# A change to a kernel

A Trainium2 kernel in raw Bass. Each change is traced through the code before it is run; then its result is given, and at the end why.

## The inputs

From the reference program:

~~~python
D_MODEL = 1024
BATCH = 1
SEQ = 2048
DEPTH = 1
GRID_W = 64
Q_BLOCK = 128
ROPE_THETA = 10000.0
EPS = 1e-6
D_MIX = D_MODEL
A_HEAD_DIM = 64
A_WIDTH = D_MIX // 2
A_HEADS = A_WIDTH // A_HEAD_DIM
A_KV_HEADS = 2
B_WIDTH = D_MIX - A_WIDTH
B_V_HEAD_DIM = 128
B_HEADS = B_WIDTH // B_V_HEAD_DIM
B_NOPE_DIM = 64
B_ROPE_DIM = 32
B_QK_DIM = B_NOPE_DIM + B_ROPE_DIM
B_Q_RANK = 384
B_KV_RANK = 256
_SIZES = (
    A_WIDTH,
    A_KV_HEADS * A_HEAD_DIM,
    A_KV_HEADS * A_HEAD_DIM,
    A_WIDTH,
    B_Q_RANK,
    B_KV_RANK,
    B_ROPE_DIM,
    B_WIDTH,
)
N_IN = int(sum(_SIZES))
_SPLITS = tuple(int(v) for v in np.cumsum(_SIZES)[:-1])
kernel_name = "hybrid_gqa_mla_parallel_groups"
_drawn_inputs = setup_inputs
def setup_inputs(seed: int = 0) -> dict:
    key = jax.random.key(seed)
    ks = jax.random.split(key, 16)
    f32 = jnp.float32
    def w(k, shape, fan_in):
        return jax.random.normal(k, shape, f32) * (fan_in ** -0.5)
    def gain(k, shape):
        return 1.0 + 0.02 * jax.random.normal(k, shape, f32)
    return {
        "x": jax.random.normal(ks[0], (BATCH, SEQ, D_MODEL), f32),
        "norm_in": gain(ks[1], (DEPTH, D_MODEL)),
        "w_in": w(ks[2], (DEPTH, D_MODEL, N_IN), D_MODEL),
        "a_q_norm": gain(ks[3], (DEPTH, A_HEAD_DIM)),
        "a_k_norm": gain(ks[4], (DEPTH, A_HEAD_DIM)),
        "b_cq_norm": gain(ks[5], (DEPTH, B_Q_RANK)),
        "b_ckv_norm": gain(ks[6], (DEPTH, B_KV_RANK)),
        "w_uq": w(ks[7], (DEPTH, B_Q_RANK, B_HEADS * B_QK_DIM), B_Q_RANK),
        "w_ukv": w(ks[8], (DEPTH, B_KV_RANK, B_HEADS * (B_NOPE_DIM + B_V_HEAD_DIM)), B_KV_RANK),
        "b_q_norm": gain(ks[9], (DEPTH, B_QK_DIM)),
        "b_k_norm": gain(ks[10], (DEPTH, B_QK_DIM)),
        "w_out": w(ks[11], (DEPTH, D_MIX, D_MODEL), D_MIX),
    }
def setup_inputs(seed=0):
    import zlib
    import numpy as np
    out = dict(_drawn_inputs(seed))
    spreads = {}
    factors = {'norm_in': 8.0,
     'a_q_norm': 8.0,
     'a_k_norm': 8.0,
     'b_cq_norm': 8.0,
     'b_ckv_norm': 8.0,
     'b_q_norm': 8.0,
     'b_k_norm': 8.0}
    for name, (base, spread) in spreads.items():
        noise = np.random.default_rng([zlib.crc32(name.encode()), seed]).standard_normal(out[name].shape)
        drawn = base * np.exp(spread * noise) if base else spread * noise
        out[name] = __import__('jax').numpy.asarray(drawn.astype(out[name].dtype))
    for name, factor in factors.items():
        out[name] = (out[name] * factor).astype(out[name].dtype)
    return out
~~~

## The kernel

This version passes the check below. Parts that the changes do not touch are left out, as marked.

~~~python
from contextlib import ExitStack
import numpy as np
import concourse.bass as bass
from concourse import mybir
F32 = mybir.dt.float32
F16 = mybir.dt.float16
ALU = mybir.AluOpType
ACT = mybir.ActivationFunctionType
AX = mybir.AxisListType.X
P = 128
SEQ, D = 2048, 1024
EPS = 1e-6
GRID_W, THETA = 64, 10000.0
HA, GA, DA = 8, 2, 64
HB, NOPE, ROPE, DVB = 4, 64, 32, 128
# ... lines 16 to 18 left out
KT = D // P
TILES = SEQ // P
PAIRS = TILES // 2
QB = 512
NQ = SEQ // QB
QT = QB // P
CAK, CBQ, CBK, NZ = 512, 640, 1024, 1408
NCH = 5 + 2 * HB
NZP = NCH * P
ZST = 8 * 16
KST = 6 * 16
ONE = 64.0
PROJ = {"cq": (1280, 384), "ckv": (1664, 288), "aq": (0, 512), "akv": (512, 256), "ag": (768, 512), "bg": (1952, 512)}
PORDER = ["cq", "ckv", "aq", "akv", "ag", "bg"]
def rope_tables():
    rows = SEQ // GRID_W
# ... lines 35 to 37 left out
    for dim in (DA, ROPE):
        half = dim // 2
# ... lines 40 to 44 left out
class Early:
    def __init__(self, region):
        part = lambda n, w: region[:, n:n + w]
        self.raw = region.bitcast(F32).rearrange("p (s c) -> p s c", s=2)
        self.ka_hl = [part(g * SEQ, SEQ) for g in range(GA)]
        self.ka_up = [part((GA + g) * SEQ, SEQ) for g in range(GA)]
        self.qa_hh = [part(2 * GA * SEQ + g * QB, QB) for g in range(GA)]
        self.qa_ml = [part(2 * GA * SEQ + (GA + g) * QB, QB) for g in range(GA)]
WS = 64.0
class Output:
    def __init__(self, nc, ctx, region, kept):
        sb = lambda n, s, d=F32: ctx.enter_context(nc.sbuf_tensor("out_" + n, s, d))
        sem = lambda n: ctx.enter_context(nc.semaphore("out_" + n))
        self.w_raw = sb("w_raw", [P, KT, D])
        half = lambda n: kept[:, n:n + 4 * D].rearrange("p (k c) -> p k c", k=KT)
        rows = lambda n: kept[:, n:n + 2 * D].bitcast(F32)
# ... lines 61 to 65 left out
        part = lambda n, w: region[:, n:n + w]
# ... lines 67 to 83 left out
    eng.dma_start(o.gt[:, h, :], G[t]).then_inc(o.s_g[h], 16)
def load_y(eng, o, t, h, YA, YB):
    for g in range(GA):
# ... lines 87 to 93 stand in the diff
        sem = lambda n: ctx.enter_context(nc.semaphore("hand_" + n))
        self.kept = sb("kept", [P, 2 * NCH * 2 * P + 2 * NZP + 2 * NZ], F16)
        kept, n = self.kept, 2 * NCH * 2 * P
        self.zT = kept[:, 0:n].rearrange("p (c t) -> p c t", t=2 * P)
        self.zh = kept[:, n:n + NZP]
        self.zl = kept[:, n + NZP:n + 2 * NZP]
        self.R1 = kept[:, n + 2 * NZP:].bitcast(F32)
        self.part = sb("part", [P, 3, 2 * QSTEPS])
        self.rowmax = sb("rowmax", [P, QT])
        self.mpair = sb("mpair", [P, 3, 2, QT], F16)
# ... lines 104 to 109 stand in the diff
        self.s_vst = sem("v_stored")
        self.s_gst = sem("gate_stored")
        self.s_q0 = sem("first_q_loaded")
        self.s_kst = sem("k_kept")
        self.s_mx = sem("max_pair")
        self.s_red = sem("max_pair_reduced")
        self.s_md = sem("max_chain")
        self.s_mr = [sem(f"max_rows{p}") for p in range(3)]
def head_columns(z):
    return z[:, CBQ:].rearrange("p (h d) -> p h d", d=P)[:, :, 0:DB]
# ... lines 120 to 143 stand in the diff
        ps = lambda n, s, d=F32: ctx.enter_context(nc.psum_tensor("p1_" + n, s, d))
        sem = lambda n: ctx.enter_context(nc.semaphore("p1_" + n))
        w_hi = sb("w_hi", [P, KT, NIN], F16)
        w_lo = sb("w_lo", [P, KT, NIN], F16)
        w_raw = early.raw
# ... lines 149 to 171 left out
        R = [sb("R0", [P, NZ]), hand.R1]
# ... lines 173 to 175 left out
        zh, zl, zT = hand.zh, hand.zl, hand.zT
        zk = eye32[:, :].bitcast(F16)
# ... lines 178 to 216 left out
        s_zh = hand.s_zh
        s_zl = hand.s_zl
        s_zth = hand.s_zth
        s_ztl = hand.s_ztl
        s_zst = hand.s_zst
# ... lines 222 to 228 left out
        s_kst = hand.s_kst
        s_fill = sem("constant_rows_filled")
        s_ksq = sem("last_k_squared")
        s_ksum = sem("last_k_sums")
        s_kdev = sem("last_k_deviations")
        s_kc = sem("last_k_chain")
# ... lines 235 to 240 stand in the diff
                (T14, "cq"), (T14, "ckv"), (T14, "aq"), (T14, "akv"), (T13, "bg"), (T14, "uq"), (T14, "ukv0"), (T14, "ukv1"),
                (T15, "cq"), (T15, "ckv"), (T15, "akv"), (T15, "aq"), (T14, "ag"), (T15, "uq"), (T15, "ukv0"), (T15, "ukv1"),
                (T14, "bg"), (T15, "ag"), (T15, "bg")]
        FIRST = [(0, "cq"), (0, "ckv"), (1, "cq"), (1, "ckv"), (0, "aq"), (1, "aq"), (0, "akv"), (0, "uq"), (0, "ukv0"), (0, "ukv1"),
                 (1, "akv"), (0, "ag"), (0, "bg"), (1, "uq"), (1, "ukv0"), (1, "ukv1"), (1, "ag"), (1, "bg")]
        def turn(t, name):
            if early_x(t):
                return FIRST.index((t, name))
            if isinstance(t, int) and t >= T13:
                return T13 * 9 + TAIL.index((t, name))
            return t * 9 + ORDER[name]
        def bank(t, name):
            return turn(t, name) % 3 if isinstance(t, int) else ORDER[name] % 3
# ... lines 254 to 258 left out
        for name in WORDER:
            if name in PROJ:
                c0, w = PROJ[name]
# ... lines 262 to 277 left out
        def half(n, b):
# ... lines 279 to 288 left out
        def keep_k(eng, pr, sem_k):
            for g in range(GA):
                rows = slice(64 * g, 64 * g + 64)
                for c, dsts in ((4, (early.ka_hl[g][0:64, :], early.ka_up[g][64:128, :])), (NCH + 4, (early.ka_hl[g][64:128, :],))):
                    for dst in dsts:
                        eng.dma_start(dst.rearrange("r (pr t) -> r pr t", pr=PAIRS)[:, pr, :], zT[rows, c, :]).then_inc(sem_k, 16)
        block = ctx.enter_context(nc.Block())
        @block.sync
        def _(sp):
# ... lines 298 to 304 left out
            def load_w(n):
# ... lines 306 to 310 left out
                for b in range(2):
                    sp.dma_start(raw[:, half(n, b), :], src[:, half(n, b), :]).then_inc(s_w[slots[n]][b], 16)
# ... lines 313 to 319 left out
            def first_pair():
# ... lines 321 to 349 left out
                turn_z(0)
                store_g(1)
            def tile(i, h, last):
# ... lines 353 to 356 left out
                if t + 1 < TILES:
                    sp.wait_ge(s_rc, t * RC)
                    load_trig(t + 1)
                turn_latents(t)
                if t + 3 < TILES:
# ... lines 362 to 368 stand in the diff
                    store_z(i - 1)
                if t == 6:
                    sp.wait_ge(s_zst, 2 * ZST)
                    first_q()
# ... lines 373 to 392 stand in the diff
                    sp.wait_ge(s_proj, turn(t - 1, "ukv1") + 1)
                sp.dma_start_transpose(latT[:, 0:5, :], lat_hi[:, :]).then_inc(s_lth, 16)
                sp.wait_ge(s_dlat, t * 2 + 2)
                sp.dma_start_transpose(latT[:, 5:10, :], lat_lo[:, :]).then_inc(s_ltl, 16)
            def turn_z(t):
                h, pr = t % 2, t // 2
                cols = slice(P * h, P * h + P)
                if t == 0:
                    sp.wait_ge(s_ones, 4)
                elif h == 0:
                    sp.wait_ge(s_zst, pr * ZST)
                    sp.wait_ge(s_kst, pr * KST)
                sp.wait_ge(s_zh, t + 1)
                sp.dma_start_transpose(zT[:, 0:NCH, cols], zh[:, :]).then_inc(s_zth, 16)
                sp.wait_ge(s_zl, t + 1)
                sp.dma_start_transpose(zT[:, NCH:, cols], zl[:, :]).then_inc(s_ztl, 16)
            def store_g(t):
                sp.wait_ge(s_ring, turn(t, "bg") + 1)
                sp.dma_start(G[t], g32[:, :]).then_inc(s_gst, 16)
            def first_q():
                for g in range(GA):
                    for s, dsts in ((0, (early.qa_hh[g][0:64, :], early.qa_hh[g][64:128, :])), (1, (early.qa_ml[g][64:128, :],))):
# ... lines 415 to 417 left out
            def store_z(pr):
                keep_k(sp, pr, s_kst)
                for s in range(2):
                    for h2 in range(2):
                        rows = slice(64 * h2, 64 * h2 + 64)
                        sp.dma_start(QA[s].rearrange("(c h) pr r t -> h pr r c t", h=2)[h2, pr],
                                     zT[rows, NCH * s:NCH * s + 4, :]).then_inc(s_zst, 16)
                    sp.dma_start(QBd[s].rearrange("h pr r t -> pr r h t")[pr],
                                 zT[0:DB, NCH * s + 5:NCH * s + 9, :]).then_inc(s_zst, 16)
                    sp.dma_start(KBd[s].rearrange("h pr r t -> pr r h t")[pr],
                                 zT[0:DB, NCH * s + 9:NCH * s + 13, :]).then_inc(s_zst, 16)
# ... lines 429 to 439 stand in the diff
            eng.wait_ge(s_rs, t * 16 - 16)
            if t > 3:
                eng.wait_ge(s_xs, t - 1)
            eng.dma_start(rsb[:, t % 2, :], RS[t].partition_broadcast(P)).then_inc(s_rsb[t % 2], 16)
        @block.gpsimd
        def _(pool):
            pool.memset(va[:, :, 2 * DA:2 * DA + 1], 1.0).then_inc(s_ones, 1)
            pool.memset(vb[:, :, 2 * DVB:2 * DVB + 1], 1.0).then_inc(s_ones, 1)
            for z in (zh, zl):
                pool.memset(z[:, CBQ:].rearrange("p (h d) -> p h d", d=P)[:, :, DB:], 0.0).then_inc(s_ones, 1)
# ... lines 450 to 452 left out
            for g in range(GA):
                pool.memset(early.ka_up[g][0:64, :], ONE).then_inc(s_fill, 1)
                pool.memset(early.qa_ml[g][0:64, :], 0.0).then_inc(s_fill, 1)
# ... lines 456 to 458 left out
        def _(act):
# ... lines 460 to 467 left out
            def x_hi(t, h):
                act.wait_ge(s_xs, t + 1)
                if not early_x(t):
                    act.wait_ge(s_proj, turn(t - 2, "bg") + 1)
                act.activation(xT[:, h, 0], xcol[:, :, :], ACT.Copy).then_inc(s_xh, 1)
# ... lines 473 to 477 left out
            def z_hi(t, h):
                act.wait_ge(s_rc, t * RC + RC)
                if not zero(t):
                    act.wait_ge(s_zth, t * 16)
                act.activation(zh[:, 0:CBQ], R[h][:, 0:CBQ], ACT.Copy)
                act.activation(head_columns(zh), head_rows(R[h][:, :]), ACT.Copy).then_inc(s_zh, 1)
# ... lines 484 to 489 left out
            def split_hi(n, b):
                raw, src, gain, hi, lo = pieces[n]
                act.wait_ge(s_w[slots[n]][b], turns[n] * 16 + 16)
                for k in range(depth[n])[half(n, b)]:
                    act.activation(hi[:, k, :], raw[:, k, :], ACT.Copy, scale=gain[:, k:k + 1]).then_inc(s_whi, 1)
# ... lines 495 to 511 left out
            def latent_hi(t, h):
# ... lines 513 to 517 left out
                act.activation(lat_hi[:, RQ:], ckv32[:, h, 0:RKV], ACT.Copy, scale=ls[:, 5:6]).then_inc(s_lat, 1)
# ... lines 519 to 532 left out
            def heads_sq(t, h):
# ... lines 534 to 536 left out
                if isinstance(t, int) and t == T15:
                    act.activation(sq[:, 0:CAK], R[h][:, 0:CAK], ACT.Square)
                    act.activation(sq[:, CBQ:], R[h][:, CBQ:], ACT.Square).then_inc(s_sq, 1)
                else:
                    act.activation(sq[:, :], R[h][:, :], ACT.Square).then_inc(s_sq, 1)
            def last_k_sq():
                act.wait_ge(s_ring, turn(T15, "akv") + 1)
                act.activation(ksq, R[1][:, CAK:CBQ], ACT.Square).then_inc(s_ksq, 1)
# ... lines 545 to 547 left out
            def last_k_hi():
                act.wait_ge(s_kc, RC)
                act.activation(zk[:, 0:P], R[1][:, CAK:CBQ], ACT.Copy).then_inc(s_kh, 1)
            def v_hi(t):
# ... lines 552 to 556 left out
                act.activation(vb[:, :, DVB:2 * DVB], vb32[:, :, :], ACT.Copy).then_inc(s_vhi, 1)
# ... lines 558 to 649 left out
        def _(dve):
# ... lines 651 to 653 left out
            def x_scale(t, h):
                dve.wait_ge(s_xc, t * 16 + 16)
                if early_x(t):
                    dve.wait_ge(s_rsp, t + 1)
                    rows = rsp[:, t, :]
                else:
                    dve.wait_ge(s_rsb[h], (t - h) * 8)
                    rows = rsb[:, h, :]
                dve.tensor_tensor(xcol[:, :, :], xcol[:, :, :], rows.unsqueeze(1).to_broadcast([P, KT, P]), ALU.mult).then_inc(s_xs, 1)
            def x_lo(t, h):
                dve.wait_ge(s_xh, t + 1)
                dve.tensor_tensor(xT[:, h, 1], xcol[:, :, :], xT[:, h, 0], ALU.subtract).then_inc(s_xt, 1)
            def z_lo(t, h):
                dve.wait_ge(s_zh, t + 1)
                if not zero(t):
# ... lines 669 to 674 stand in the diff
                    dve.wait_ge(s_whi, rows_before[n] + k + 1)
                    dve.scalar_tensor_tensor(out=lo[:, k, :], in0=raw[:, k, :], scalar=gain[:, k:k + 1],
                                             in1=hi[:, k, :], op0=ALU.mult, op1=ALU.subtract).then_inc(s_wlo, 1)
# ... lines 678 to 684 left out
            def latent_lo(t, h):
# ... lines 686 to 690 left out
                dve.scalar_tensor_tensor(out=lat_lo[:, 0:RQ], in0=cq32[:, h, :], scalar=ls[:, 4:5], in1=lat_hi[:, 0:RQ],
                                         op0=ALU.mult, op1=ALU.subtract)
                dve.scalar_tensor_tensor(out=lat_lo[:, RQ:], in0=ckv32[:, h, 0:RKV], scalar=ls[:, 5:6], in1=lat_hi[:, RQ:],
                                         op0=ALU.mult, op1=ALU.subtract).then_inc(s_dlat, 1)
            def heads_sum(t):
# ... lines 696 to 698 left out
                na = 8 if isinstance(t, int) and t == T15 else 10
                dve.tensor_reduce(rstat[:, 0, 0:na], sq[:, 0:na * DA].rearrange("p (h d) -> p h d", d=DA), AX, ALU.add).then_inc(s_hsum, 1)
                dve.tensor_reduce(rstat[:, 0, 10:18], sq[:, CBQ:].rearrange("p (h d) -> p h d", d=DB), AX, ALU.add).then_inc(s_hsum, 1)
            def v_lo(t):
# ... lines 703 to 709 stand in the diff
                refine(((0, na, DA), (10, 18, DB)), s_rc, t * RC)
                ra = Rh[:, 0:na * DA].rearrange("p (h d) -> p h d", d=DA)
# ... lines 712 to 717 stand in the diff
                if na == 8:
                    dve.tensor_tensor(Rh[:, 0:CAK], Rh[:, 0:CAK], gains[:, 0:CAK], ALU.mult)
                    dve.tensor_tensor(Rh[:, CBQ:], Rh[:, CBQ:], gains[:, CBQ:], ALU.mult).then_inc(s_rc, 1)
                else:
                    dve.tensor_tensor(Rh[:, :], Rh[:, :], gains[:, :], ALU.mult).then_inc(s_rc, 1)
# ... lines 723 to 768 left out
            def rotate_add(parts):
                for r, t2, nh, c0, w in parts:
                    last_op = dve.tensor_tensor(r, r, t2, ALU.add)
                return last_op
            def rotate_heads(t, h, n_max=()):
                parts, tr = rotation(t, h), trg[:, h, :]
                dve.wait_ge(s_rc, t * RC + 6)
                dve.wait_ge(s_trig[h], (t - h) * 8 + 16)
                if n_max:
                    first_reduce(dve, hand, n_max[0])
                rotate_cross(parts, tr).then_inc(s_rc, 1)
                if n_max:
                    first_reduce(dve, hand, n_max[1])
                dve.wait_ge(s_rc, t * RC + 7)
# ... lines 783 to 792 stand in the diff
            def last_k_sum():
                dve.wait_ge(s_ksq, 1)
                dve.tensor_reduce(rstat[:, 0, 8:10], ksq.rearrange("p (h d) -> p h d", d=DA), AX, ALU.add).then_inc(s_ksum, 1)
            def last_k_chain():
                rk = R[1][:, CAK:CBQ].rearrange("p (h d) -> p h d", d=DA)
                parts, tr = ((rk, T2[:, CAK:CBQ].rearrange("p (h d) -> p h d", d=DA), GA, 0, 64),), trg[:, 1, :]
# ... lines 799 to 802 left out
                dve.tensor_tensor(R[1][:, CAK:CBQ], R[1][:, CAK:CBQ], gains[:, CAK:CBQ], ALU.mult).then_inc(s_kc, 1)
                dve.wait_ge(s_kc, 6)
                dve.wait_ge(s_trig[1], (T15 - 1) * 8 + 16)
# ... lines 806 to 808 left out
                dve.wait_ge(s_kc, 8)
                rotate_add(parts).then_inc(s_kc, 1)
            def last_k_lo():
# ... lines 812 to 818 stand in the diff
                dve.wait_ge(hand.s_md, 2)
                dve.scalar_tensor_tensor(out=hand.mpair[:, 0, 1, :], in0=hand.rowmax[:, :], scalar=-1.0 / ONE,
                                         in1=hand.mpair[:, 0, 0, :], op0=ALU.mult, op1=ALU.subtract).then_inc(hand.s_md, 1)
            def first_pair():
# ... lines 823 to 853 left out
                rotate_heads(0, 0)
                heads_sum(1)
                v_lo(1)
                z_lo(0, 0)
                heads_chain(1, 1)
            def tile(i, h, last):
# ... lines 860 to 864 left out
                x_scale(t + 1, 1 - h)
                latent_rstd(t, h)
                latent_lo(t, h)
# ... lines 868 to 875 stand in the diff
                    scale_heads(t, h)
                else:
                    heads_chain(t, h)
            def last_pair(h):
                t = T14 + h
                latent_rstd(t, h)
                if h == 0:
                    x_scale(T15, 1)
                rotate_heads(t - 1, 1 - h)
                latent_lo(t, h)
                if h == 0:
                    z_lo(T13, 1)
# ... lines 888 to 908 stand in the diff
                for k, terms in enumerate(steps):
                    if new:
                        weights(piece, k)
# ... lines 912 to 926 stand in the diff
            def up(t, new):
                pe.wait_ge(s_lth, t * 16 + 16)
                pe.wait_ge(s_ltl, t * 16 + 16)
                steps = [[(latT[:, k, :], uq_hi[:, k, :]), (latT[:, k, :], uq_lo[:, k, :]), (latT[:, 5 + k, :], uq_hi[:, k, :])]
                         for k in range(3)]
                project(t, "uq", 384, "uq", steps, new)
                for n in range(2):
                    cols = slice(384 * n, 384 * n + 384)
                    steps = [[(latT[:, 3 + k, :], ukv_hi[:, k, cols]), (latT[:, 3 + k, :], ukv_lo[:, k, cols]),
                              (latT[:, 8 + k, :], ukv_hi[:, k, cols])] for k in range(2)]
                    project(t, f"ukv{n}", 384, "ukv", steps, new)
            def first_pair():
# ... lines 939 to 948 left out
                proj_in(1, 1, "aq", False)
                proj_in(0, 0, "akv", True)
                up(0, True)
                proj_in(1, 1, "akv", False)
                proj_in(0, 0, "ag", True)
                proj_in(0, 0, "bg", True)
                up(1, False)
                proj_in(1, 1, "ag", False)
                proj_in(1, 1, "bg", False)
            def tile(i, h, last):
                t = i * 2 + h
                pe.wait_ge(s_xt, t + 1)
                if last:
                    last_pair(h)
                    return
# ... lines 964 to 975 stand in the diff
            def last_pair(h):
                t = T14 + h
                proj_in(t, h, "cq", False)
                proj_in(t, h, "ckv", False)
                if h == 0:
                    proj_in(T14, 0, "aq", False)
                    proj_in(T14, 0, "akv", False)
                    proj_in(T13, 1, "bg", False)
                else:
                    proj_in(T15, 1, "akv", False)
                    proj_in(T15, 1, "aq", False)
                    proj_in(T14, 0, "ag", False)
# ... lines 988 to 997 stand in the diff
    return isinstance(t, int) and t < 2
def phase2(nc, early, hand, o, QA, QBd, KBd, VA, VB, YA, YB, G, w_out):
    STEPS = 8
    HALF = 3 * STEPS
    N = SEQ // QB * HB
    N32, NP = 4, 12
    MPAIRS = 8
    LEAD = 11
# ... lines 1006 to 1009 left out
    KW = 2 * QB
    with ExitStack() as ctx:
        sb = lambda n, s, d=F32: ctx.enter_context(nc.sbuf_tensor("p2_" + n, s, d))
        ps = lambda n, s, d=F32: ctx.enter_context(nc.psum_tensor("p2_" + n, s, d))
        sem = lambda n: ctx.enter_context(nc.semaphore("p2_" + n))
        ka_hl, ka_up = early.ka_hl, early.ka_up
        qa_hh, qa_ml = early.qa_hh, early.qa_ml
# ... lines 1017 to 1029 left out
        part, rowmax, mpair, mx = hand.part, hand.rowmax, hand.mpair, hand.mx
# ... lines 1031 to 1043 left out
        s_mx, s_red, s_md, s_mr = hand.s_mx, hand.s_red, hand.s_md, hand.s_mr
# ... lines 1045 to 1083 left out
        def _(sp):
# ... lines 1085 to 1097 left out
            def load_kb(h):
                for dst, s, r0, r1 in ((kb_1[0:96, :], 0, 0, 96), (kb_1[96:128, :], 1, 0, 32),
# ... lines 1100 to 1102 left out
                    sp.dma_start(dst.rearrange("r (pr t) -> r pr t", pr=PAIRS), src).then_inc(s_kb, 16)
# ... lines 1104 to 1117 left out
            def max_rows(i, pos):
# ... lines 1119 to 1121 left out
                if i > 0:
                    sp.wait_ge(s_st, (i - 1) * HALF + (pos + 1) * STEPS)
                for dst, r0 in ((qa_ml[g], 0),) if kind == "a" else ((qb_3, 32), (qb_3, 96)):
# ... lines 1125 to 1151 stand in the diff
                max_rows(i, 1)
                if i == 0:
                    sp.wait_ge(hand.s_zst, PAIRS * ZST)
# ... lines 1155 to 1160 left out
                if not more:
                    sp.wait_ge(s_yst, i * 48 - 48)
                    sp.wait_ge(hand.s_gst, TILES * 16)
# ... lines 1164 to 1172 left out
                if more:
                    sp.wait_ge(s_mx, i * HALF + HALF)
# ... lines 1175 to 1193 left out
        def _(pool):
# ... lines 1195 to 1210 left out
            def lo(i, s, first):
# ... lines 1212 to 1215 left out
                pool.tensor_tensor(pl[:, s % NP, 1, :], p32[:, s % N32, QB:], ph[:, s % NP, 1, :], ALU.subtract).then_inc(s_lop, 1)
# ... lines 1217 to 1227 left out
        def _(act):
            def copy_acc(i, pos, first):
# ... lines 1230 to 1232 left out
                act.activation(acc_sb[:, :, :].rearrange("p (b j) c -> p b j c", b=2), accv, ACT.Copy).then_inc(s_acc, 1)
            def step(i, s, first):
# ... lines 1235 to 1249 left out
                act.activation(ph[:, s % NP, :, :].rearrange("p a b -> p (a b)"), p32[:, s % N32, :], ACT.Copy).then_inc(s_hi, 1)
            def body(i, first, last):
                for s in range(HALF):
                    step(i, s, first)
                    if last and s == 18:
                        high(0)
# ... lines 1256 to 1264 stand in the diff
        @block.vector
        def _(dve):
            def reduce(i, e):
                c = e % MPAIRS
                dve.wait_ge(s_mx, i * HALF + e + 1)
                dve.tensor_reduce(part[:, e // MPAIRS % 3, 2 * c:2 * c + 2], mx[:, :, :], AX, ALU.max).then_inc(s_red, 1)
            def max_done(i, upos, start):
                pos, u = upos % 3, i * 3 + upos
                dve.wait_ge(s_red, (u + 1) * MPAIRS)
                dve.tensor_reduce(rowmax[:, :], part[:, pos, :].rearrange("p (j k) -> p j k", k=4), AX, ALU.max).then_inc(s_md, 1)
# ... lines 1275 to 1279 left out
                dve.scalar_tensor_tensor(out=mpair[:, pos, 1, :], in0=rowmax[:, :], scalar=-1.0 / ONE,
                                         in1=mpair[:, pos, 0, :], op0=ALU.mult, op1=ALU.subtract).then_inc(s_md, 1)
# ... lines 1282 to 1287 left out
            def lo(i, s, first):
# ... lines 1289 to 1292 left out
                dve.tensor_tensor(pl[:, s % NP, 0, :], p32[:, s % N32, 0:QB], ph[:, s % NP, 0, :], ALU.subtract).then_inc(s_lo, 1)
# ... lines 1294 to 1298 left out
            def body(i, first, last):
                for s in range(HALF):
# ... lines 1301 to 1314 left out
                    if last and s == 20:
                        dve.wait_ge(o.s_yh, 1)
                        dve.tensor_tensor(o.yl[:, 0, :], o.yg[:, 0, :], o.yh[:, 0, :], ALU.subtract).then_inc(o.s_yl, 1)
# ... lines 1318 to 1322 left out
            def split_w(k):
                ks, cols = slice(2 * k, 2 * k + 2), slice(0, 512)
                if k == 0:
                    dve.wait_ge(o.s_wout, KT * 16)
                dve.tensor_scalar(o.w_hi[:, ks, :], o.w_raw[:, ks, cols], WS, None, ALU.mult).then_inc(o.s_whi, 1)
# ... lines 1328 to 1339 stand in the diff
            split_w(2)
            gate(1)
            denominator(N - 1, 2, False)
            split_w(3)
        @block.tensor
        def _(pe):
            def max_pair(i, e, start):
                pos, c = e // MPAIRS, e % MPAIRS
                g, kind = UNITS[pos % 3]
                if not start:
                    pe.wait_ge(s_red, i * HALF + e)
                if c == 0:
                    loaded(i + pos // 3, pos % 3)
                queries = slice(c // 2, QB, QT)
                for x in range(2):
                    k0 = (c % 2 * 2 + x) * QB
                    keys = slice(k0, k0 + QB)
                    if kind == "a":
                        rows, k = (slice(0, 64), ka_hl[g]) if x == 0 else (slice(64, 128), ka_up[g])
                        mm = pe.matmul(mx[:, x, :], qa_hh[g][rows, queries], k[rows, keys], start=True, stop=True)
                    else:
                        mm = pe.matmul(mx[:, x, :], qb_m[:, queries], kb_m[:, keys], start=True, stop=True)
                mm.then_inc(s_mx, 1)
# ... lines 1363 to 1368 left out
            def scores(i, s, first):
# ... lines 1370 to 1380 left out
                for b in range(2):
                    k0 = (s % STEPS * 2 + b) * P
# ... lines 1383 to 1390 left out
                if kind == "b":
                    for b, r0 in ((0, 0), (1, 64)):
                        k0 = (s % STEPS * 2 + b) * P
# ... lines 1394 to 1396 left out
            def pv(i, v, first):
# ... lines 1398 to 1411 left out
                for j in range(QT):
                    hi, lo = ph[:, slot, b, j * P:(j + 1) * P], pl[:, slot, b, j * P:(j + 1) * P]
                    a = accv[:, j // 2, j % 2, :]
                    new, end = t == 0 and j % 2 == 0, t == TILES - 1
                    if kind == "a":
                        pe.matmul(a, hi, vas[:, t, g, :], start=new, stop=False, skip_group_check=True)
                        last = pe.matmul(a[:, DA:], lo, vas[:, t, g, DA:], start=False, stop=end, skip_group_check=True)
                    else:
                        pe.matmul(a, hi, vbs[:, t, DVB:], start=new, stop=False, skip_group_check=True)
# ... lines 1421 to 1424 left out
            def body(i, first, last):
                v = -PV_CARRY
                for s in range(HALF):
                    scores(i, s, first)
                    if not (last and s + LEAD >= HALF):
                        max_pair(i, s + LEAD, False)
                    for _ in range(PV_HALVES[s]):
# ... lines 1432 to 1439 stand in the diff
def phase3(nc, o, x, YA, YB, G, out):
    with ExitStack() as ctx:
        sb = lambda n, s, d=F32: ctx.enter_context(nc.sbuf_tensor("p3_" + n, s, d))
        ps = lambda n, s, d=F32: ctx.enter_context(nc.psum_tensor("p3_" + n, s, d))
        sem = lambda n: ctx.enter_context(nc.semaphore("p3_" + n))
# ... lines 1445 to 1471 left out
        def _(sp):
# ... lines 1473 to 1490 left out
            for h in range(2):
                sp.wait_ge(s_out[h], PAIRS * 16)
        @block.scalar
        def _(act):
# ... lines 1495 to 1497 left out
            def split_hi(c):
                for k in range(KT // 2):
                    ks, cols = slice(2 * k, 2 * k + 2), slice(c * 512, (c + 1) * 512)
                    act.activation(w_hi[c][:, ks, :], w_raw[:, ks, cols], ACT.Copy, scale=WS).then_inc(s_whi1, 1)
            def tile(t, h, i, first, last):
                if first and h == 0:
                    split_hi(1)
                if not first:
                    act.wait_ge(s_yg, t * 2 + 2)
                    act.wait_ge(s_yt[h], i * 16)
                    act.activation(yh[:, h, :], yg[:, h, :], ACT.Copy).then_inc(s_yh, 1)
                if first and h == 1:
                    act.wait_ge(o.s_yst, SEQ // QB * HB * 48)
# ... lines 1511 to 1517 left out
        def _(dve):
# ... lines 1519 to 1525 left out
            def residual(t, h, i, early):
                for c in range(2):
                    cols = slice(c * 512, (c + 1) * 512)
# ... lines 1529 to 1534 left out
            def split_lo(c, part):
                for k in part:
                    ks, cols = slice(2 * k, 2 * k + 2), slice(c * 512, (c + 1) * 512)
                    dve.wait_ge(s_whi1, k + 1)
                    dve.scalar_tensor_tensor(out=w_lo[c][:, ks, :], in0=w_raw[:, ks, cols], scalar=WS,
                                             in1=w_hi[c][:, ks, :], op0=ALU.mult, op1=ALU.subtract).then_inc(s_wlo, 1)
            def tile(t, h, i, first, last):
# ... lines 1542 to 1544 left out
                if first:
                    dve.wait_ge(s_yh, 2)
                    dve.tensor_tensor(yl[:, 1, :], yg[:, 1, :], yh[:, 1, :], ALU.subtract).then_inc(s_yl, 1)
# ... lines 1548 to 1553 left out
                dve.tensor_tensor(yl[:, h, :], yg[:, h, :], yh[:, h, :], ALU.subtract).then_inc(s_yl, 1)
# ... lines 1555 to 1560 left out
        def _(pe):
            def tile(t, h, i, first, last):
                pe.wait_ge(s_yt[h], i * 16 + 16)
                for c in range(2):
# ... lines 1565 to 1573 left out
                    for k in range(KT):
                        mm = pe.matmul(po[h][c][:, :], yT[:, h, 1, k, :], w_hi[c][:, k, :], start=False, stop=k == KT - 1)
                    mm.then_inc(s_po, 1)
            loop(pe, tile)
def layer(nc, x, x_cols, w_in, w_uq, w_ukv, g_in, g_cq, g_ckv, g_heads, trig, eye, w_out, out):
# ... lines 1579 to 1588 left out
    with ExitStack() as ctx:
        region = ctx.enter_context(nc.sbuf_tensor("early", [P, 2 * KT * 512 * 2], F16))
        early = Early(region[:, :])
        hand = Handover(nc, ctx)
# ... lines 1593 to 1615 left out
~~~

## The check

Each version is built for the chip and then run in the instruction-level simulator with its race detector on. The run must end, and the outputs must be finite and agree with the reference within bounds. A version can fail by a data race, a semaphore race, a deadlock, NaN or inf, wrong values, a read of memory that it has not written, or a refusal by the build. The simulator fills memory that was never written with NaN and refuses most reads of bytes that still belong to an earlier tile.

## Change 1, to the kernel above

~~~diff
--- before.py
+++ after.py
@@ -87,7 +87,8 @@
         eng.dma_start(o.ya[:, h, g * 4:g * 4 + 4, :], YA[g].rearrange("h t p d -> t p h d")[t]).then_inc(o.s_y[h], 16)
     eng.dma_start(o.yb[:, h], YB.rearrange("h t p d -> t p h d")[t]).then_inc(o.s_y[h], 16)
 QSTEPS = 8
-FIRST_MAX = [0, 2, 4, 6, 1, 3, 5, 7]
+FIRST_MAX = [(0, 0), (0, 2), (0, 4), (0, 6), (1, 0), (1, 2), (0, 1), (0, 3), (0, 5), (0, 7)]
+EARLY_MAX = 6
 class Handover:
     def __init__(self, nc, ctx):
         sb = lambda n, s, d=F32: ctx.enter_context(nc.sbuf_tensor("hand_" + n, s, d))
@@ -104,6 +105,8 @@
         self.mx = ctx.enter_context(nc.psum_tensor("hand_mx", [P, 2, QB], F32))
         self.s_zh = sem("z_hi")
         self.s_zl = sem("z_lo")
+        self.s_zha = sem("last_grouped_heads_hi")
+        self.s_zla = sem("last_grouped_heads_lo")
         self.s_zth = sem("z_hi_turned")
         self.s_ztl = sem("z_lo_turned")
         self.s_zst = sem("zT_stored")
@@ -120,24 +123,24 @@
 def head_rows(r):
     return r[:, CBQ:].rearrange("p (h d) -> p h d", d=DB)
 def first_max_pair(pe, hand, early, n):
-    c = FIRST_MAX[n]
+    g, c = FIRST_MAX[n]
     if n == 0:
         pe.wait_ge(hand.s_q0, 96)
         pe.wait_ge(hand.s_kst, 4 * KST)
     else:
         pe.wait_ge(hand.s_red, n)
-    if n == 4:
+    if n == EARLY_MAX:
         pe.wait_ge(hand.s_kst, PAIRS * KST)
     queries = slice(c // 2, QB, QT)
     for x in range(2):
         k0 = (c % 2 * 2 + x) * QB
-        rows, k = (slice(0, 64), early.ka_hl[0]) if x == 0 else (slice(64, 128), early.ka_up[0])
-        mm = pe.matmul(hand.mx[:, x, :], early.qa_hh[0][rows, queries], k[rows, k0:k0 + QB], start=True, stop=True)
+        rows, k = (slice(0, 64), early.ka_hl[g]) if x == 0 else (slice(64, 128), early.ka_up[g])
+        mm = pe.matmul(hand.mx[:, x, :], early.qa_hh[g][rows, queries], k[rows, k0:k0 + QB], start=True, stop=True)
     mm.then_inc(hand.s_mx, 1)
 def first_reduce(dve, hand, n):
-    c = FIRST_MAX[n]
+    g, c = FIRST_MAX[n]
     dve.wait_ge(hand.s_mx, n + 1)
-    dve.tensor_reduce(hand.part[:, 0, 2 * c:2 * c + 2], hand.mx[:, :, :], AX, ALU.max).then_inc(hand.s_red, 1)
+    dve.tensor_reduce(hand.part[:, g, 2 * c:2 * c + 2], hand.mx[:, :, :], AX, ALU.max).then_inc(hand.s_red, 1)
 def phase1(nc, early, hand, x, x_cols, w_in, w_uq, w_ukv, g_in, g_cq, g_ckv, g_heads, trig, eye, RS, QA, QBd, KBd, VA, VB, G):
     with ExitStack() as ctx:
         sb = lambda n, s, d=F32: ctx.enter_context(nc.sbuf_tensor("p1_" + n, s, d))
@@ -235,6 +238,7 @@
         s_kh = sem("last_k_hi")
         s_kl = sem("last_k_lo")
         s_kt = sem("last_k_turned")
+        s_gl = sem("grouped_heads_lo")
         ORDER = {"cq": 0, "ckv": 1, "aq": 2, "akv": 3, "ag": 4, "uq": 5, "ukv0": 6, "ukv1": 7, "bg": 8}
         T12, T13, T14, T15 = range(TILES - 4, TILES)
         TAIL = [(T13, "cq"), (T13, "ckv"), (T13, "aq"), (T13, "akv"), (T13, "ag"), (T13, "uq"), (T13, "ukv0"), (T13, "ukv1"),
@@ -362,7 +366,8 @@
                     load_x(t + 3)
                 if t + 2 < TILES:
                     load_cols(t + 2)
-                turn_z(t - 1)
+                if t < T15:
+                    turn_z(t - 1)
                 if h == 0:
                     sp.wait_ge(s_zth, t * 16)
                     sp.wait_ge(s_ztl, t * 16)
@@ -373,20 +378,30 @@
                 if t == T15:
                     turn_k()
                     keep_k(sp, PAIRS - 1, s_kst)
+                    turn_rest()
                 if t >= T14:
                     store_g(t - 1)
                 store_v(t)
                 if t < T13:
                     store_g(t)
             def turn_k():
-                cols = slice(P, 2 * P)
+                sp.wait_ge(s_zst, (PAIRS - 1) * ZST)
+                sp.wait_ge(s_kst, (PAIRS - 1) * KST)
+                sp.wait_ge(s_zh, T14 + 1)
+                sp.dma_start_transpose(zT[:, 4:5, 0:P], zh[:, CAK:CBQ]).then_inc(s_kt, 16)
+                sp.wait_ge(s_gl, 1)
+                sp.dma_start_transpose(zT[:, NCH + 4:NCH + 5, 0:P], zl[:, CAK:CBQ]).then_inc(s_kt, 16)
                 sp.wait_ge(s_kh, 1)
-                sp.dma_start_transpose(zT[:, 4:5, cols], zk[:, 0:P]).then_inc(s_kt, 16)
+                sp.dma_start_transpose(zT[:, 4:5, P:2 * P], zk[:, 0:P]).then_inc(s_kt, 16)
                 sp.wait_ge(s_kl, 1)
-                sp.dma_start_transpose(zT[:, NCH + 4:NCH + 5, cols], zk[:, P:]).then_inc(s_kt, 16)
-                sp.wait_ge(s_zth, T15 * 16)
-                sp.wait_ge(s_ztl, T15 * 16)
-                sp.wait_ge(s_kt, 32)
+                sp.dma_start_transpose(zT[:, NCH + 4:NCH + 5, P:2 * P], zk[:, P:]).then_inc(s_kt, 16)
+                sp.wait_ge(s_kt, 64)
+            def turn_rest():
+                sp.dma_start_transpose(zT[:, 5:NCH, 0:P], zh[:, CBQ:]).then_inc(s_zth, 16)
+                sp.dma_start_transpose(zT[:, 0:4, 0:P], zh[:, 0:CAK]).then_inc(s_zth, 16)
+                sp.wait_ge(s_zl, T14 + 1)
+                sp.dma_start_transpose(zT[:, NCH + 5:, 0:P], zl[:, CBQ:]).then_inc(s_ztl, 16)
+                sp.dma_start_transpose(zT[:, NCH:NCH + 4, 0:P], zl[:, 0:CAK]).then_inc(s_ztl, 16)
             def turn_latents(t):
                 sp.wait_ge(s_lat, t * 5 + 5)
                 if t > 0:
@@ -429,11 +444,11 @@
             first_pair()
             for t in range(2, TILES):
                 tile(t // 2, t % 2, t >= T14)
-            store_g(T15)
             sp.wait_ge(s_fill, 2 * GA)
             sp.wait_ge(hand.s_md, 3)
             for r in range(2):
                 sp.dma_start(early.qa_ml[0][r:r + 1, :], hand.mpair[:, 0, r, :]).then_inc(hand.s_mr[0], 16)
+            store_g(T15)
         def spread_rstd(eng, t):
             eng.wait_ge(s_dx, t + 1)
             eng.dma_start(RS[t], stat[:, t % 2, 2:3]).then_inc(s_rs, 16)
@@ -669,6 +684,12 @@
                     dve.wait_ge(s_ztl, t * 16)
                 dve.tensor_tensor(zl[:, 0:CBQ], R[h][:, 0:CBQ], zh[:, 0:CBQ], ALU.subtract)
                 dve.tensor_tensor(head_columns(zl), head_rows(R[h][:, :]), head_columns(zh), ALU.subtract).then_inc(s_zl, 1)
+            def grouped_lo():
+                dve.wait_ge(s_zh, T14 + 1)
+                dve.wait_ge(s_ztl, T14 * 16)
+                dve.tensor_tensor(zl[:, 0:CBQ], R[0][:, 0:CBQ], zh[:, 0:CBQ], ALU.subtract).then_inc(s_gl, 1)
+            def latent_heads_lo():
+                dve.tensor_tensor(head_columns(zl), head_rows(R[0][:, :]), head_columns(zh), ALU.subtract).then_inc(s_zl, 1)
             def split_lo(n, b):
                 raw, src, gain, hi, lo = pieces[n]
                 for k in range(depth[n])[half(n, b)]:
@@ -703,7 +724,7 @@
                 dve.wait_ge(s_vhi, t + 1)
                 dve.tensor_tensor(va[:, :, 0:DA], va32[:, :].rearrange("p (g d) -> p g d", d=DA), va[:, :, DA:2 * DA], ALU.subtract)
                 dve.tensor_tensor(vb[:, :, 0:DVB], vb32[:, :, :], vb[:, :, DVB:2 * DVB], ALU.subtract).then_inc(s_vlo, 1)
-            def scale_heads(t, h):
+            def scale_heads(t, h, n_max=()):
                 na = 8 if isinstance(t, int) and t == T15 else 10
                 Rh = R[h]
                 dve.wait_ge(s_hdev, t + 1)
@@ -712,6 +733,8 @@
                 rb = Rh[:, CBQ:].rearrange("p (h d) -> p h d", d=DB)
                 dve.tensor_tensor(ra, ra, rstat[:, 2, 0:na].unsqueeze(2).to_broadcast([P, na, DA]), ALU.mult)
                 dve.tensor_tensor(rb, rb, rstat[:, 2, 10:18].unsqueeze(2).to_broadcast([P, 8, DB]), ALU.mult).then_inc(s_rc, 1)
+                if n_max:
+                    first_reduce(dve, hand, n_max[0])
                 dve.wait_ge(s_rc, t * RC + 5)
                 if zero(t):
                     dve.wait_ge(s_gains, 16)
@@ -783,10 +806,9 @@
                 rotate_along(parts, tr).then_inc(s_rc, 1)
                 if n_max:
                     first_reduce(dve, hand, n_max[2])
+                    first_rows()
                 dve.wait_ge(s_rc, t * RC + 8)
                 rotate_add(parts).then_inc(s_rc, 1)
-                if n_max:
-                    first_reduce(dve, hand, n_max[3])
             def heads_chain(t, h):
                 scale_heads(t, h)
                 rotate_heads(t, h)
@@ -812,7 +834,7 @@
                 dve.wait_ge(s_kh, 1)
                 dve.tensor_tensor(zk[:, P:], R[1][:, CAK:CBQ], zk[:, 0:P], ALU.subtract).then_inc(s_kl, 1)
             def first_rows():
-                dve.wait_ge(hand.s_red, QSTEPS)
+                dve.wait_ge(hand.s_red, len(FIRST_MAX))
                 dve.tensor_reduce(hand.rowmax[:, :], hand.part[:, 0, :].rearrange("p (j k) -> p j k", k=4), AX, ALU.max).then_inc(hand.s_md, 1)
                 dve.wait_ge(hand.s_md, 1)
                 dve.tensor_scalar(hand.mpair[:, 0, 0, :], hand.rowmax[:, :], -1.0 / ONE, None, ALU.mult).then_inc(hand.s_md, 1)
@@ -868,8 +890,8 @@
                 z_lo(t - 1, 1 - h)
                 x_lo(t + 1, 1 - h)
                 if isinstance(t, int):
-                    for n in range(2):
-                        first_reduce(dve, hand, 2 * (t - T12) + n)
+                    for n in range(3):
+                        first_reduce(dve, hand, 3 * (t - T12) + n)
                 heads_sum(t)
                 v_lo(t)
                 if last_tiles(t):
@@ -888,21 +910,21 @@
                     x_lo(T15, 1)
                 else:
                     last_k_sum()
+                    grouped_lo()
                     last_k_chain()
-                    z_lo(T14, 0)
                     last_k_lo()
+                    latent_heads_lo()
                 heads_sum(t)
                 v_lo(t)
-                scale_heads(t, h)
+                scale_heads(t, h, (EARLY_MAX,) if h == 1 else ())
             loop(dve, first_pair, lambda i, last: [tile(i, h, last) for h in range(2)])
-            rotate_heads(T15, 1, (4, 5, 6, 7))
-            first_rows()
+            rotate_heads(T15, 1, (EARLY_MAX + 1, EARLY_MAX + 2, EARLY_MAX + 3))
         @block.tensor
         def _(pe):
             def weights(piece, k):
                 pe.wait_ge(s_whi, rows_before[WORDER.index(piece)] + k + 1)
                 pe.wait_ge(s_wlo, rows_before[WORDER.index(piece)] + k + 1)
-            def project(t, name, w, piece, steps, new, n_max=None, at=None):
+            def project(t, name, w, piece, steps, new, n_max={}):
                 ring_t = ring[bank(t, name)]
                 if not (early_x(t) and turn(t, name) < 3):
                     pe.wait_ge(s_ring, turn(t, name) - 2)
@@ -912,15 +934,15 @@
                     for m, (a, b) in enumerate(terms):
                         last = pe.matmul(ring_t[:, 0:w], a, b, start=(k == 0 and m == 0),
                                          stop=(k == len(steps) - 1 and m == len(terms) - 1))
-                    if k == at:
-                        first_max_pair(pe, hand, early, n_max)
+                    if k in n_max:
+                        first_max_pair(pe, hand, early, n_max[k])
                 last.then_inc(s_proj, 1)
-            def proj_in(t, h, name, new, n_max=None, at=None):
+            def proj_in(t, h, name, new, n_max={}):
                 c0, w = PROJ[name]
                 cols = slice(c0, c0 + w)
                 steps = [[(xT[:, h, 0, k, :], w_hi[:, k, cols]), (xT[:, h, 0, k, :], w_lo[:, k, cols]),
                           (xT[:, h, 1, k, :], w_hi[:, k, cols])] for k in range(KT)]
-                project(t, name, w, name, steps, new, n_max, at)
+                project(t, name, w, name, steps, new, n_max)
             def rstd_rows(t):
                 pe.wait_ge(s_dx, t + 1)
                 pe.transpose(rsp[:, t, :], stat[:, t, 2:3].to_broadcast([P, P]), eye32[:, :]).then_inc(s_rsp, 1)
@@ -964,12 +986,14 @@
                 proj_in(t, h, "cq", False)
                 proj_in(t, h, "ckv", False)
                 proj_in(t, h, "aq", False)
+                if isinstance(t, int):
+                    first_max_pair(pe, hand, early, 3 * (t - T12))
                 proj_in(t, h, "akv", False)
                 if isinstance(t, int):
-                    first_max_pair(pe, hand, early, 2 * (t - T12))
+                    first_max_pair(pe, hand, early, 3 * (t - T12) + 1)
                 proj_in(t, h, "ag", False)
                 if isinstance(t, int):
-                    first_max_pair(pe, hand, early, 2 * (t - T12) + 1)
+                    first_max_pair(pe, hand, early, 3 * (t - T12) + 2)
                 up(t, False)
                 if not last_tiles(t):
                     proj_in(t, h, "bg", False)
@@ -988,10 +1012,8 @@
                 up(t, False)
             loop(pe, first_pair, lambda i, last: [tile(i, h, last) for h in range(2)])
             proj_in(T14, 0, "bg", False)
-            proj_in(T15, 1, "ag", False, 4, 4)
-            first_max_pair(pe, hand, early, 5)
-            proj_in(T15, 1, "bg", False, 6, 5)
-            first_max_pair(pe, hand, early, 7)
+            proj_in(T15, 1, "ag", False, {0: EARLY_MAX, 5: EARLY_MAX + 1})
+            proj_in(T15, 1, "bg", False, {0: EARLY_MAX + 2, 4: EARLY_MAX + 3})
 def zero(t):
     return isinstance(t, int) and t == 0
 def early_x(t):
@@ -1125,27 +1147,34 @@
                     for r in range(2):
                         sp.dma_start(dst[r0 + r:r0 + r + 1, :], mpair[:, pos, r, :]).then_inc(s_mr[pos], 16)
             def turn_last(half, sem_z, sem_t, z, c0):
-                cols = slice(P, 2 * P)
                 sp.wait_ge(sem_z, TILES)
-                sp.dma_start_transpose(hand.zT[:, c0:c0 + 4, cols], z[:, 0:4 * P]).then_inc(sem_t, 16)
-                sp.dma_start_transpose(hand.zT[:, c0 + 5:c0 + NCH, cols], z[:, 5 * P:]).then_inc(sem_t, 16)
+                sp.dma_start_transpose(hand.zT[:, c0 + 5:c0 + NCH, P:2 * P], z[:, CBQ:]).then_inc(sem_t, 16)
+            def store_last(half, sem_t, c0):
                 sp.wait_ge(sem_t, TILES * 16 + 16)
                 for dst, c in ((KBd, 9), (QBd, 5)):
                     sp.dma_start(dst[half].rearrange("h pr r t -> pr r h t")[PAIRS - 1],
                                  hand.zT[0:DB, c0 + c:c0 + c + 4, :]).then_inc(hand.s_zst, 16)
-            def store_last_q(half, c0):
+            def turn_last_q(sem_a, sem_t, z, c0):
+                sp.wait_ge(sem_a, 1)
+                sp.dma_start_transpose(hand.zT[:, c0:c0 + 4, P:2 * P], z[:, 0:CAK]).then_inc(sem_t, 16)
+            def store_last_q(half, sem_t, c0):
+                sp.wait_ge(sem_t, TILES * 16 + 32)
                 for h2 in range(2):
                     rows = slice(64 * h2, 64 * h2 + 64)
                     sp.dma_start(QA[half].rearrange("(c h) pr r t -> h pr r c t", h=2)[h2, PAIRS - 1],
                                  hand.zT[rows, c0:c0 + 4, :]).then_inc(hand.s_zst, 16)
+            turn_last(0, hand.s_zh, hand.s_zth, hand.zh, 0)
             sp.wait_ge(hand.s_vst, TILES * 32)
             sp.dma_start(vas[:, :, :, :], VA.rearrange("t p g c -> p t g c")).then_inc(s_va, 16)
-            turn_last(0, hand.s_zh, hand.s_zth, hand.zh, 0)
+            store_last(0, hand.s_zth, 0)
+            turn_last(1, hand.s_zl, hand.s_ztl, hand.zl, NCH)
             sp.wait_ge(hand.s_zst, (PAIRS - 1) * ZST + 32)
             load_bm(0, 0)
-            turn_last(1, hand.s_zl, hand.s_ztl, hand.zl, NCH)
-            store_last_q(0, 0)
-            store_last_q(1, NCH)
+            turn_last_q(hand.s_zha, hand.s_zth, hand.zh, 0)
+            turn_last_q(hand.s_zla, hand.s_ztl, hand.zl, NCH)
+            store_last(1, hand.s_ztl, NCH)
+            store_last_q(0, hand.s_zth, 0)
+            store_last_q(1, hand.s_ztl, NCH)
             w_rows = w_out.rearrange("l (k p) n -> (l p) k n", p=P)
             for i in range(N):
                 more = i + 1 < N
@@ -1256,9 +1285,9 @@
             def high(t):
                 act.wait_ge(o.s_yg, t * 2 + 2)
                 act.activation(o.yh[:, t, :], o.yg[:, t, :], ACT.Copy).then_inc(o.s_yh, 1)
-            act.wait_ge(hand.s_zth, (TILES - 1) * 16)
-            act.activation(hand.zh[:, 0:CBQ], hand.R1[:, 0:CBQ], ACT.Copy)
+            act.wait_ge(hand.s_zth, TILES * 16)
             act.activation(head_columns(hand.zh), head_rows(hand.R1), ACT.Copy).then_inc(hand.s_zh, 1)
+            act.activation(hand.zh[:, 0:CAK], hand.R1[:, 0:CAK], ACT.Copy).then_inc(hand.s_zha, 1)
             loop(act, body)
             copy_acc(N - 1, 2, False)
             high(1)
@@ -1328,12 +1357,13 @@
                 dve.wait_ge(o.s_whi, k + 1)
                 dve.scalar_tensor_tensor(out=o.w_lo[:, ks, :], in0=o.w_raw[:, ks, cols], scalar=WS,
                                          in1=o.w_hi[:, ks, :], op0=ALU.mult, op1=ALU.subtract).then_inc(o.s_wlo, 1)
-            for e in range(MPAIRS, LEAD):
-                reduce(0, e)
+            dve.wait_ge(s_mx, LEAD)
+            dve.tensor_reduce(part[:, 1, 2:4], mx[:, :, :], AX, ALU.max).then_inc(s_red, 1)
             dve.wait_ge(hand.s_zh, TILES)
-            dve.wait_ge(hand.s_ztl, (TILES - 1) * 16)
-            dve.tensor_tensor(hand.zl[:, 0:CBQ], hand.R1[:, 0:CBQ], hand.zh[:, 0:CBQ], ALU.subtract)
+            dve.wait_ge(hand.s_ztl, TILES * 16)
             dve.tensor_tensor(head_columns(hand.zl), head_rows(hand.R1), head_columns(hand.zh), ALU.subtract).then_inc(hand.s_zl, 1)
+            dve.wait_ge(hand.s_zha, 1)
+            dve.tensor_tensor(hand.zl[:, 0:CAK], hand.R1[:, 0:CAK], hand.zh[:, 0:CAK], ALU.subtract).then_inc(hand.s_zla, 1)
             loop(dve, body)
             lo(N - 1, HALF - 1, False)
             split_w(1)
@@ -1432,8 +1462,8 @@
                         if not (first and v < 0):
                             pv(i, v, first)
                         v += 1
-            for e in range(MPAIRS, LEAD):
-                max_pair(0, e, False)
+            pe.wait_ge(s_red, len(FIRST_MAX))
+            max_pair(0, MPAIRS + 1, True)
             loop(pe, body)
             for v in range(2 * HALF - PV_CARRY, 2 * HALF):
                 pv(N - 1, v, False)
~~~

### Trace

1. Hunks in order.
 - FIRST_MAX becomes ten (g, c) pairs, with EARLY_MAX = 6.
 - New semaphores `s_zha`, `s_zla` (handover) and `s_gl` (phase 1).
 - `first_max_pair` and `first_reduce` index by g (ka, qa_hh, part, bank mx).
 - SP: `turn_z(T14)` is dropped. `turn_k` turns chunk 4 of both halves (`s_kt` to 64), and `turn_rest` turns the other chunks of T14 (`s_zth`, `s_ztl` +32 each). `store_g(T15)` moves to the end.
 - DVE: `grouped_lo`, `latent_heads_lo`, a reduce inside `scale_heads`, and `first_rows` inside `rotate_heads`. Early reduces go three per tile.
 - PE: early pairs three per tile, and `n_max` becomes a dict.
 - Phase 2 SP: turns and stores of T15 are split and reordered (`s_zth`, `s_ztl`, `s_zst`). ACT and DVE split T15 by columns. DVE and PE start with one pair instead of three.

2. Are the ten pairs complete, and are their inputs ready?
 - n 0..5 are (0,0),(0,2),(0,4),(0,6),(1,0),(1,2). Every c is even, so k0 is 0 and 512, covering keys 0..1023, which is pairs 0..3. `wait_ge(hand.s_kst, 4 * KST)` is 384, six DMAs of 16 per pair.
 - Could pair 4 help meet 384? `turn_z` of tile 8 waits `s_kst` for pr*KST = 384 before SP can reach `store_z(4)`, so it cannot.
 - Group 1's queries come from `first_q`, which loops over g: 2*3*16 = 96, all waited for at n = 0.
 - n 6..9 have odd c and wait for all of PAIRS*KST. That closes the inputs.

3. Counts around mx. Pair n waits `s_red >= n`, and reduce n waits `s_mx >= n+1`.
 - T12 takes n 0,1,2 and T13 takes 3,4,5 on both PE and DVE. `scale_heads(T15)` takes 6, and `rotate_heads` takes 7,8,9.
 - PE has 6 and 7 in `ag` and 8 and 9 in `bg`.
 - `first_rows` waits `s_red` 10 and reads `part[:, 0, :]`, all of whose eight c values are now written.
 - Phase 2: PE waits 10 and runs e = 9 (c = 1). DVE waits `s_mx` 11 and writes `part[:, 1, 2:4]`, which is 2c = 2. `s_red` becomes 11, which is what body's e = 11 waits for. Consistent.
 - The old e = 8 called `loaded(0, 1)`; that call is gone. Its body is left out. The printed group-1 inputs were awaited at n = 0 and n = 6.

4. Is there a cycle at T15?
 - DVE blocks in `scale_heads` on `s_mx` 7. PE pair 6 blocks on the last `keep_k`, which needs `s_kt` 64, which needs `s_gl`, `s_kh` and `s_kl`.
 - `grouped_lo`, `last_k_chain`, `last_k_lo` and `latent_heads_lo` all precede `scale_heads` on DVE.
 - `grouped_lo` waits `s_zh` 15. ACT's `z_hi(T14)` needs `s_zth` 224, and `turn_z(T13)`, still called at t = 14, supplies it.
 - `turn_rest` waits `s_zl` 15, which `latent_heads_lo` gives before `scale_heads`.
 - The T15 `bg` matmuls need ring turns up to `ukv1` evacuated; those evacuation lines are left out. On the printed lines there is no cycle.
 - SP's late `s_md` 3 wait needs pair 9, which does not depend on `store_g(T15)` in any printed line.

5. T14's buffers in the new turns.
 - `turn_k` waits `s_zst` 7*128 and `s_kst` 7*96 before overwriting zT, so `store_z(6)` and its `keep_k` have finished reading.
 - `zh[:, CBQ:]` is 1664-640 = 1024 columns, or 8 chunks, matching 5:13. `zh[:, 0:CAK]` is 4 chunks, matching 0:4. All of these are 2-byte transposes from SBUF to SBUF on SP, one transposing stream among the printed issuers.
 - `s_zth` goes from 224 to 256 through two DMAs. Phase 2's ACT waits TILES*16 = 256, the full total, before rewriting zh. DVE does the same with `s_ztl`. The columns CAK:CBQ are not rewritten. Closed by totals.

6. Phase 2 SP, half 0.
 - `turn_last(0)` adds 16 to `s_zth`. `store_last(0)` waits TILES*16+16 = 272. Issued on `s_zth` so far: 256 + 16 = 272. Only completion of everything can reach it.
 - Then `s_zst` is waited at 7*128+32 = 928, and only `store_last(0)`'s two DMAs have been added. Also a total.
 - `store_last_q(0)` waits 288 after `turn_last_q` on zh: 272 + 16. Also a total.

7. Half 1, with the same arithmetic but another order. SP issues:
 - `turn_last(1, hand.s_zl, hand.s_ztl, hand.zl, NCH)`: transpose X into `zT[:, NCH+5:, P:2P]`, `s_ztl` +16.
 - wait `s_zst` 928, then `load_bm(0, 0)`.
 - `turn_last_q(hand.s_zha, ...)`, on `s_zth`.
 - `turn_last_q(hand.s_zla, hand.s_ztl, hand.zl, NCH)`: transpose Y into chunks NCH..NCH+3, `s_ztl` +16.
 - `store_last(1, hand.s_ztl, NCH)`: wait `s_ztl >= 272`, then store chunks NCH+9 and NCH+5, which X writes.
 
 At that wait 256 + 16 (X) + 16 (Y) = 288 is issued, so 272 is a partial count. Can Y supply it?

8. Does anything make X complete before Y is issued?
 - The 928 wait concerns `store_last(0)`, issued before X.
 - `s_zha` comes from ACT after `s_zth` 256. `s_zla` comes from DVE after `s_zha`, and DVE's only `s_ztl` wait there is 256, satisfied by `turn_rest`. None of them looks at X.
 - `load_bm`'s body is left out, but the stores printed before it give it no `s_ztl` value to need.
 - PE's start depends on `s_red` only. So X and Y may be in flight together.

9. Does the queue order them? The Trainium skill's DMA page says completion is not FIFO per issuing engine. It also says that with two DMAs in flight on one semaphore, a wait for the first can pass on the second's early increments, giving stale data; an SDMA engine's strongly ordered write covers only that engine. With 16 increments from each, eight of X and eight of Y already make 272. `store_last(1)` would then read zT bytes X has not written. The preceding order (turn, wait and store before the next turn on that semaphore) avoided this, as half 0 still does. This is a wait that different increments can meet.

10. Remaining places.
 - `store_last_q(1)` waits 288, a total. `s_zst` finally reaches 896 + 32*4 = 1024 = PAIRS*ZST.
 - `turn_last_q` on zh is safe: `store_last(0)` already waited for 272.
 - Operands are legal: mx is read by DVE as its one PSUM input, and the new subtracts are in SBUF at matching partitions.
 - Pairs issued inside a projection's accumulation use mx, another PSUM tensor, so its first matmul clears another bank's bits only.

11. Weighing. Maximum bookkeeping, T14 turns and lockstep counts close. One fault stays open: `s_ztl >= 272` in `store_last(1)` with two unordered transposes adding to it. It is a semaphore race by construction, whatever the timing. The stale store behind it would be only a possible consequence. The doubt is whether the detector treats transposes of one SP queue as ordered. The forecast is that the run is stopped by a semaphore race on `z_lo_turned`.

Verdict before the run: it fails with a semaphore race (chance of passing: 25 in 100).

### Result

The version failed with a semaphore race.

~~~text
SemaphoreRace: SP (I-3601) waits for semaphore $105 hand_z_lo_turned >= 272, which can be met by SP (I-3592) (incremented it to 272) and also by SP (I-3599) (incremented it to 288): on hardware the wait may pass after either.
~~~

## Trying a fix

Steps 7 to 9 found it. I-3592 is X from `turn_last(1, ...)`, I-3599 is Y from `turn_last_q(hand.s_zla, ...)`, and I-3601 is `store_last(1, ...)`'s wait for 272. Y must be issued after that wait, as half 0 already orders its own pair.

~~~diff
--- before.py
+++ after.py
@@ -1172,6 +1172,6 @@
             load_bm(0, 0)
             turn_last_q(hand.s_zha, hand.s_zth, hand.zh, 0)
+            store_last(1, hand.s_ztl, NCH)
             turn_last_q(hand.s_zla, hand.s_ztl, hand.zl, NCH)
-            store_last(1, hand.s_ztl, NCH)
             store_last_q(0, hand.s_zth, 0)
             store_last_q(1, hand.s_ztl, NCH)
~~~

At the wait for 272 only 256 + 16 has been issued on `s_ztl`, and Y is issued after it; 288 stays a total. The stores still follow the `s_zst` wait for 928, and the final 1024 is unchanged. X needs only `s_zl`, so no cycle arises in printed lines. What remains is a second fault the first one hid, perhaps in the early maxima or left-out evacuations; the recount of those counters closes, so passing is likely. Chance of passing: 84 in 100.

The patched version passed the check.

The run confirms that the swap removes the race; the patched version was not run on a chip. It cures the fault: 272 is now all that has been issued on `s_ztl` at that wait. It gives up the overlap of Y with X and the stores' wait, and keeps the rest of the change. "Y must be issued after that wait" is too strong: a semaphore of its own for Y would also do.

## Why change 1 failed

A wait for at least a count is safe from an increment it did not count when that increment is ordered after the wait or after the increments that were counted. The rule is the race detector's, and the Trainium skill's page on DMA agrees that two transfers can fill each other's count.

Before the change the same `TILES * 16 + 16` was a total: 15 tiles gave 240, and both transposes of `turn_last` added 32.

On a chip, stale `zT` chunks could reach `KBd` and `QBd` (not run).

The trace in hindsight. The deciding work is steps 7 to 9.

Step 1 lists `mx` with what is indexed by g, which is false: the code indexes `hand.mx` by `x` alone.

Step 9 is false in one aside. It says of the preceding order "turn, wait and store before the next turn on that semaphore". There `turn_last` issued both transposes on the semaphore first and then waited for the full total.

The result settles step 11's doubt: the detector does not take the increments of these two transposes on SP as ordered. Step 3 on `loaded(0, 1)`, step 4 on ring evacuation and step 8 on `load_bm` rested partly on left-out lines. The patched version passed with those lines as they were, so no second fault showed there.

To carry over. When a change adds or reorders increments of one semaphore, such as DMA completions, add up everything that may have been issued on it by the time each wait passes. A threshold below that sum names no particular transfer unless the increments it leaves out are ordered after those it counts, even if the same threshold was a full total before.
